# A change to a kernel

A Trainium2 kernel in raw Bass. Each change is traced through the code before it is run; then its result is given, and at the end why.

## The inputs

From the reference program:

~~~python
D_MODEL = 1024
BATCH = 1
SEQ = 256
DEPTH = 2
GRID_W = 64
CTX_LEN = 256
HEAD_DIM = 64
MLA_HEADS = D_MODEL // (2 * HEAD_DIM)
MLA_Q_RANK = 3 * D_MODEL // 8
MLA_KV_RANK = D_MODEL // 4
MLA_NOPE = HEAD_DIM
MLA_ROPE = HEAD_DIM // 2
MLA_QK = MLA_NOPE + MLA_ROPE
MLA_V = HEAD_DIM
NA_HEADS = D_MODEL // (2 * HEAD_DIM)
NA_WIN_ROWS = 8
NA_WIN_COLS = 16
D_IN = MLA_Q_RANK + MLA_KV_RANK + MLA_ROPE + 3 * NA_HEADS * HEAD_DIM
ROPE_THETA = 10000.0
Q_BLOCK = 128
CONV_WIDTH = 31
PEER_HEADS = 8
PEER_N_KEYS = 128
PEER_N_EXPERTS = PEER_N_KEYS * PEER_N_KEYS
PEER_TOPK = 16
PEER_KEY_DIM = 256
PEER_TOKEN_BLOCK = 128
EPS = 1e-6
CHUNK = 64
RMS_EPS = 1e-6
D_FF = 2816
DA_HEADS = 4
DA_HEAD_DIM = 64
DA_V_DIM = 2 * DA_HEAD_DIM
DA_WIDTH = DA_HEADS * DA_V_DIM
ML_HEADS = 4
ML_QK_DIM = 64
ML_V_DIM = 128
ML_WIDTH = ML_HEADS * ML_V_DIM
ML_CONV = 4
ML_QK_COLS = 2 * ML_HEADS * ML_QK_DIM
MIX_WIDTH = DA_WIDTH + ML_WIDTH
SPLIT_IDX = tuple(int(s) for s in np.cumsum(COLS)[:-1])
def setup_inputs(seed=0):
    out = dict(first_inputs(seed))
    for name, value in second_inputs(seed + 1).items():
        if name != "x":
            out[name + "_2"] = value
    return out
def setup_inputs(seed=0):
    import zlib
    import numpy as np
    out = dict(_drawn_inputs(seed))
    spreads = {}
    factors = {'g_norm1': 2.741,
     'mla_g_qa': 8.0,
     'mla_g_kva': 4.627,
     'mla_g_q': 8.0,
     'mla_g_k': 8.0,
     'na_g_q': 8.0,
     'na_g_k': 8.0,
     'na_rpb': 6.724,
     'conv_b_pw1': 18.234,
     'conv_b_ln': 8.297,
     'ml_conv_b_2': 7.95,
     'g_norm2': 3.027,
     'conv_b_dw': 8.0,
     'conv_g_ln': 2.979,
     'conv_b_pw2': 3.104}
    for name, (base, spread) in spreads.items():
        noise = np.random.default_rng([zlib.crc32(name.encode()), seed]).standard_normal(out[name].shape)
        drawn = base * np.exp(spread * noise) if base else spread * noise
        out[name] = jnp.asarray(drawn.astype(out[name].dtype))
    for name, factor in factors.items():
        out[name] = (out[name] * factor).astype(out[name].dtype)
    return out
~~~

## The kernel

This version passes the check below. Parts that the changes do not touch are left out, as marked.

~~~python
import itertools
import math
from collections import namedtuple
from contextlib import ExitStack
import numpy as np
import concourse.bass as bass
from concourse import mybir
F32 = mybir.dt.float32
F32R = mybir.dt.float32r
U32 = mybir.dt.uint32
ALU = mybir.AluOpType
ACT = mybir.ActivationFunctionType
AX_X = mybir.AxisListType.X
P = 128
D = 1024
KC = D // P
T = 256
TB = T // P
# ... lines 19 to 27 left out
FF_TILES = 2816 // P
# ... lines 29 to 39 left out
SLOTS = 4
HALF = D // 2
# ... lines 42 to 48 left out
PICKS = H * TB * TOPK
# ... lines 50 to 91 left out
PHASES = [("ada", 0), ("attn", 0), ("peer", 0), ("conv", 0), ("peer", 1)]
for _l in range(LAYERS):
    PHASES += [("ffn", 2 * _l), ("mix", _l), ("ffn", 2 * _l + 1)]
BLOCKS = [ph for ph in PHASES if ph[0] in ("ffn", "mix")]
Use = namedtuple("Use", "unit first per")
Product = namedtuple("Product", "bank use per on_tile unit ready ready_per")
class Plan:
# ... lines 99 to 126 left out
    def products(self, period, times=1, tiles=None):
# ... lines 128 to 184 left out
        before, plan.bank_set = plan.bank_set, banks
# ... lines 186 to 302 left out
def bass_two_blocks(nc, stream, mod_rows_in, c_rows, x_cols, ctx_cols, cols_in, const_in, tab_attn, tab_mix, rpb_windows, keys_in, gain_rows,
# ... lines 304 to 307 left out
    with ExitStack() as ctx:
        def sb(name, shape, dt=F32):
            return ctx.enter_context(nc.sbuf_tensor(name, shape, dt))
        def sem(name):
            return ctx.enter_context(nc.semaphore(name))
        weights = sb("weights", [P, SLOTS, D])
# ... lines 314 to 331 left out
        ps = ctx.enter_context(nc.psum_tensor("ps", [P, 8, 512], F32))
        h_tok = h_res[:, :, :].rearrange("p c t -> p (c t)").rearrange("p (b n) -> p b n", b=TB)
        x_tok = sq[:, :].rearrange("p (b n) -> p b n", b=TB)
        row_root = sb("row_root", [P, 4, TB])
# ... lines 336 to 340 left out
        def y_tok(b):
            return ps[:, 2 * b:2 * b + 2, :].rearrange("p b n -> p (b n)")
# ... lines 343 to 410 left out
        V = carve([("diags", EARLY_TAPS * P), ("pad", KC * PAD), ("acc", KC * T), ("sg", 4 * T), ("tmp", 2 * T), ("rows", 3 * D)])
# ... lines 412 to 417 left out
        M = carve([("z", 16 * T), ("vd", TB * 512), ("vl", TB * 512), ("tab", 6 * T), ("rt", 2 * 2 * T),
# ... lines 419 to 421 left out
        z = M["z"].rearrange("p (c t) -> p c t", c=16)
        vd = M["vd"].rearrange("p (b n) -> p b n", b=TB)
        vl = M["vl"].rearrange("p (b n) -> p b n", b=TB)
        cos_d, sin_d = M["tab"][:, 0:T], M["tab"][:, T:2 * T]
        da_mask = M["tab"][:, 2 * T:4 * T].rearrange("p (b k) -> p b k", b=TB)
        causal = M["tab"][:, 4 * T:6 * T].rearrange("p (b k) -> p b k", b=TB)
        da_rt = M["rt"].rearrange("p (b c t) -> p b c t", b=2, c=2)
        da_sh = M["sh"].rearrange("p (b c t) -> p b c t", b=AHEAD, c=2)
        da_pr = M["pr"].rearrange("p (b c t) -> p b c t", b=AHEAD, c=2)
# ... lines 431 to 436 stand in the diff
        u_t = M["ut"].rearrange("p (b h) -> p b h", b=TB)
        ml_arg = M["arg"].rearrange("p (b s t) -> p b s t", b=2, s=TB)
        ml_e = M["e"].rearrange("p (b s t) -> p b s t", b=2, s=TB)
        ml_w = M["w"].rearrange("p (b s t) -> p b s t", b=2, s=TB)
        ml_emn = M["emn"].rearrange("p (b t) -> p b t", b=2)
        ml_den = M["den"].rearrange("p (b t) -> p b t", b=2)
        heads = [(P, A["qn"], NOPE, "na_g_q"), (P, A["kn"], NOPE, "na_g_k"), (QK, A["qm"][0:QK, :], QK, "g_q"),
                 (QK, A["km"][0:QK, 0:4 * S2], QK, "g_k"), (QK, A["km"][0:QK, 4 * S2:8 * S2], QK, "g_k")]
        halves = lambda a: [a[:, 0:D], a[:, D:2 * D]]
        c_row = mod_flat[:, 0:D]
        row_ring = halves(A["oT"]) + halves(A["pt"]) + [A["spare"], mod_flat[:, D:2 * D], A["ctx"][:, D:2 * D]]
        late_rows = [V["rows"][:, D * k:D * (k + 1)] for k in range(3)] + \
            [R["uv"][:, D * (TAP_ROWS + k):D * (TAP_ROWS + k + 1)] for k in range(LATE_ROWS - 3)]
# ... lines 450 to 454 left out
        SPLIT_BASE, PART_BASE = {}, {}
        for f in range(2 * LAYERS):
            key = ("ffn", f)
            SPLIT_BASE[key], PART_BASE[key] = 3 * FF_TILES * f, 5 * FF_TILES * f
        A_BASE = {key: KC * place for place, key in enumerate(BLOCKS)}
        PARTS = {key: 5 * FF_TILES for key in PART_BASE}
        slot_loaded = [sem(f"slot_loaded{s}") for s in range(SLOTS)]
        tile_done = [sem(f"tile_done{s}") for s in range(SLOTS)]
        hi_ready = sem("hi_ready")
        lo_first = sem("lo_first")
        part_used = sem("part_used")
# ... lines 466 to 479 left out
        dve_order = sem("dve_order")
# ... lines 481 to 548 left out
        y_first = sem("y_first")
        row_sq = sem("row_sq")
        row_log = sem("row_log")
        rows_rooted = sem("rows_rooted")
        scaled_first = sem("scaled_first")
        scaled_second = sem("scaled_second")
        rows_added = sem("rows_added")
        def value(u, i=0):
            return u.first + u.per * i
        def wait_product(eng, pr, i=0, back=0):
            sems = tile_done if pr.on_tile else bank_ready
# ... lines 560 to 565 left out
        def stream_tile(pl, i, o):
            firsts, body = pl["t_first"], pl["t_body"]
            if o < len(firsts):
                return firsts[o], 0
            k = o - len(firsts)
            return body[k % len(body)], i + k // len(body)
# ... lines 572 to 577 left out
        FEEDS = {k: 8 * (j + 1) for j, k in enumerate(["lat", "ctx", "peer0", "conv", "peer1"])}
        SQUARED = {"peer0": 0, "conv": KC, "peer1": 2 * KC}
        squared = {"peer0": sq[:, :], "conv": R["uv"][:, (TAP_ROWS - 2) * D:TAP_ROWS * D], "peer1": V["pad"][:, 0:KC * T]}
        def scaled_rows(s):
            return x_tok if BLOCKS[s][0] == "ffn" else M["y"].rearrange("p (b n) -> p b n", b=TB)
        def gate_up(s, pr, q, i):
            return ps[:, 0, :] if s and q == 0 and isinstance(i, int) and i == 0 else bank(pr)
        def old_rows(s, b):
            return h_tok[:, b, :] if s else y_tok(b)
# ... lines 587 to 590 left out
        def _(sp):
            sp.dma_start(cols[:, 0:COLS_FIRST], cols_in[:, 0:COLS_FIRST]).then_inc(cols_first, 16)
            def load(slot, before, index):
                if not (isinstance(before, int) and before == 0):
                    sp.wait_ge(tile_done[slot], before)
                sp.dma_start(weights[:, slot:slot + 1, :],
                             stream[bass.ds(index, 1)].rearrange("o p n -> p o n")).then_inc(slot_loaded[slot], 16)
            loads = [x for x in plan.loads if x[2] < n_tiles]
            k = 0
            while k < len(loads):
# ... lines 601 to 612 left out
                if groups > 1 and loads[k][1] == 1:
                    for q in range(SLOTS):
                        slot, use, index = loads[k + q]
# ... lines 616 to 619 left out
                if groups > 1:
                    with sp.Fori(0, groups) as i:
                        for q in range(SLOTS):
                            slot, use, index = loads[k + q]
# ... lines 624 to 626 left out
                for q in range(run):
                    slot, use, index = loads[k + q]
                    load(slot, use - 1, index)
                k += run
            for b in range(TB):
                sp.wait_ge(rows_added, TB * (len(BLOCKS) - 1) + b + 1)
                sp.dma_start(out[:, b, :], h_tok[:, b, :]).then_inc(stored, 16)
            sp.wait_ge(stored, 16 * TB)
        @block.gpsimd
        def _(pool):
# ... lines 637 to 647 left out
            def attn():
# ... lines 649 to 657 left out
                for b in range(TB):
# ... lines 659 to 662 left out
                    pool.tensor_tensor(nb[:, b], nb[:, b], mask.to_broadcast([P, T // GRID_W, H, GRID_W]), ALU.add).then_inc(nb_ready, 1)
                weight_rows(BIAS_AT[-1], EARLY_ROWS)
            def peer(l):
                base = PICKS * l
                for k in range(PICKS):
                    if k % TOPK == 0:
                        pool.wait_ge(expert_ready, CHOICES * l + k // TOPK + 1)
                    if base + k >= PAIR_RING:
                        pool.wait_ge(v_used, base + k - PAIR_RING + 1)
# ... lines 672 to 683 left out
        def _(act):
# ... lines 685 to 732 left out
            def split_high_half(pl, i, o, half):
                t, _ = stream_tile(pl, i, o)
                part = slice(HALF * half, HALF * (half + 1))
                act.activation(w_hi[:, o % 2, part], weights[:, t.unit, part], ACT.Copy).then_inc(hi_ready, 1)
            def split_high(pl, i, o, used):
                t, turn = stream_tile(pl, i, o)
                act.wait_ge(slot_loaded[t.unit], 16 * value(t, turn))
                for half in range(2):
                    used[half]()
                    split_high_half(pl, i, o, half)
            def row_root_of(n, b, row, scale, eps):
                act.activation(x_tok[:, b, :], row, ACT.Square,
                               accum_out=row_root[:, n % 2, b:b + 1]).then_inc(row_sq, 1)
                act.wait_ge(row_sq, TB * n + b + 1)
                root_b = row_root[:, 2 + n % 2, b:b + 1]
                act.activation(root_b, row_root[:, n % 2, b:b + 1], ACT.Ln, scale=scale,
                               bias=const(eps)).then_inc(row_log, 1)
                act.wait_ge(row_log, TB * n + b + 1)
                act.activation(root_b, root_b, ACT.Exp, scale=-0.5).then_inc(rows_rooted, 1)
            def pre_row(s, b):
                if s:
                    act.wait_ge(rows_added, TB * (s - 1) + b + 1)
                else:
                    act.wait_ge(h_turned, 1)
                row_root_of(2 * s, b, old_rows(s, b), 1.0 / D, "eps")
            def scale_last(s):
# ... lines 759 to 768 stand in the diff
                t = PL["mix", l]["t", MIX_SPLIT[o][0], MIX_SPLIT[o][1]]
                part = slice(HALF * half, HALF * (half + 1))
                act.activation(w_hi[:, o % 2, part], weights[:, t.unit, part], ACT.Copy).then_inc(mix_hi, 1)
            def mix_landed(l, o):
                t = PL["mix", l]["t", MIX_SPLIT[o][0], MIX_SPLIT[o][1]]
                act.wait_ge(slot_loaded[t.unit], 16 * value(t))
            def mix_high(l, o):
                mix_landed(l, o)
                for half in range(2):
                    if half and o - 2 < COLUMN_SPLITS:
                        wait_product(act, PL["mix", l][MIX_SPLIT[o - 2]])
                    else:
                        act.wait_ge(mix_used, halves_used(l, o - 2) + half + 1)
                    mix_high_half(l, o, half)
            def open_mix(l):
                act.wait_ge(part_used, PART_BASE["ffn", 2 * l] + PARTS["ffn", 2 * l] - 2)
                mix_landed(l, 0)
                mix_high_half(l, 0, 0)
                mix_high_half(l, 0, 1)
# ... lines 788 to 797 left out
            def start_split(pl, o):
                t, turn = stream_tile(pl, 0, o)
                act.wait_ge(slot_loaded[t.unit], 16 * value(t, turn))
            def open_split(f):
                pl = PL["ffn", f]
                if PART_BASE["ffn", f]:
                    act.wait_ge(part_used, PART_BASE["ffn", f] - 2)
                start_split(pl, 0)
                split_high_half(pl, 0, 0, 0)
                split_high_half(pl, 0, 0, 1)
# ... lines 808 to 814 left out
            def attn():
# ... lines 816 to 850 left out
                act.wait_ge(tile_done[pl["t_vn"][3].unit], pl["t_vn"][3].first)
                for b in range(4):
                    act.activation(vn[:, b, :], ps[:, b, :], ACT.Copy).then_inc(vn_ready, 1)
# ... lines 854 to 894 left out
            def peer(l):
                pl = PL["peer", l]
                key = f"peer{l}"
                base = PICKS * l
# ... lines 899 to 917 left out
                def gelu(first, end):
                    act.wait_ge(dot_done, base + end)
                    act.activation(act_out[:, first:end], act_raw[:, first:end], ACT.Gelu).then_inc(gelu_done, 1)
                def diagonals(n):
                    act.wait_ge(weighed, WEIGHED * l + n + 1)
                    for k in range(SPAN * n, SPAN * (n + 1)):
                        if base + k >= DIAGS:
                            act.wait_ge(v_used, base + k - DIAGS + 1)
# ... lines 926 to 955 left out
                act.wait_ge(v_used, base + PICKS - TOPK)
                for half in range(2):
                    act.activation(y_rows[:, half, :], ps[:, half, :], ACT.Copy).then_inc(y_copied, 1)
            def conv_phase():
# ... lines 960 to 984 left out
                inverse_root(pl["var"], rstd[:, 0, :], D)
# ... lines 986 to 990 left out
            def ffn(f):
                pl = PL["ffn", f]
                l, j = f // 2, f % 2
                s = BLOCKS.index(("ffn", f))
                if s == 0:
                    open_split(f)
# ... lines 997 to 1008 stand in the diff
                gu = pl["gu"]
                base = PART_BASE["ffn", f]
                def silu(q, i):
                    pr = gu[q % 2]
                    wait_product(act, pr, i * 2 + q // 2)
                    act.activation(act_ring[:, q % 2, :], gate_up(s, pr, q, i)[:, 0:T], ACT.Silu).then_inc(act_ready, 1)
                def part(i, n):
                    return lambda: act.wait_ge(part_used, i * 20 + (base + n))
# ... lines 1017 to 1026 left out
                split_high(pl, 0, 2, (part(0, 1), part(0, 2)))
                split_high(pl, 0, 3, (part(0, 3), lambda: wait_product(act, gu[0])))
                silu(0, 0)
                with act.Fori(0, 5) as i:
                    for q in range(4):
# ... lines 1032 to 1054 stand in the diff
                def weights_of(h):
                    pr = pl["spread", h]
                    act.wait_ge(ml_arg_ready, 4 * l + h + 1)
                    taken(act.activation(ml_emn[:, h % 2, :], bank(pr)[:, T:2 * T], ACT.Exp), pr)
                    for n in range(TB):
# ... lines 1060 to 1062 left out
                def values_copy(dst, y0, last):
                    act.wait_ge(mix_used, halves_used(l, MIX_SPLIT.index(last) + 1))
                    for b in range(TB):
                        act.activation(dst[:, b, :], ps[:, y0 + b, :], ACT.Copy).then_inc(v_mix, 1)
# ... lines 1067 to 1106 left out
                for c in range(8):
                    mix_high(l, 7 + c)
                    z_copy(c)
                    if c == 6:
                        act.wait_ge(ml_conv, l + 1)
                        act.activation(M["cv"], M["cv"], ACT.Silu).then_inc(ml_silu, 1)
# ... lines 1113 to 1158 left out
                pair_root(0)
                turn_copy(6)
                turn_copy(7)
                head_copy(3)
# ... lines 1163 to 1170 stand in the diff
                    todo[name](k)
        @block.tensor
        def _(pe):
            def claim(pr, i=0):
                if pr.use > 1:
                    pe.wait_ge(bank_taken[pr.bank], pr.use - 1 + pr.per * i)
            def loaded(t, i=0):
                pe.wait_ge(slot_loaded[t.unit], 16 * value(t, i))
            def finish(ins, pr):
                ins.then_inc(bank_ready[pr.bank], 1)
            def wt(t, k, a=0, b=P):
                return weights[:, t.unit, k * P + a:k * P + b]
            def linear(t, dst, rhs, i=0, start=True, chunks=None, a=0, b=P):
                loaded(t, i)
                for k in range(KC):
                    if chunks is not None:
                        pe.wait_ge(a_ready, chunks - KC + k + 1)
# ... lines 1188 to 1203 left out
            def norm(pr, key):
                pe.wait_ge(squares_ready, NORMS[key] + 1)
                sum_squares(pr, lambda k: sq[:, k * T:(k + 1) * T], KC)
            def ada_block(part, q, i=0):
# ... lines 1208 to 1210 left out
                for m, t in enumerate(tiles[4 * q:4 * q + 4]):
# ... lines 1212 to 1217 left out
                    ins.then_inc(tile_done[t.unit], 1)
# ... lines 1219 to 1240 left out
            def turn(pr, pieces):
# ... lines 1242 to 1245 left out
            def attn():
# ... lines 1247 to 1256 left out
                for m, t in enumerate(pl["t_cq"]):
                    pr = pl["cq"][m]
                    claim(pr)
                    linear(t, bank(pr)[:, 0:T], lat, chunks=FEEDS["lat"] if m == 0 else None) \
                        .then_inc(tile_done[t.unit], 1)
                pe.wait_ge(a_ready, FEEDS["ctx"])
                for m, t in enumerate(pl["t_ckv"]):
                    pr = pl["ckv"][m]
                    claim(pr)
                    linear(t, bank(pr), both).then_inc(tile_done[t.unit], 1)
                t, pr = pl["t_kr"][0], pl["kr"]
                claim(pr)
                linear(t, bank(pr)[NOPE:QK, :], both, b=ROPE).then_inc(tile_done[t.unit], 1)
                for m, t in enumerate(pl["t_qn"]):
                    pr = pl["qn"][m]
                    claim(pr)
                    linear(t, bank(pr)[:, 0:T], lat).then_inc(tile_done[t.unit], 1)
# ... lines 1274 to 1276 left out
                for m, t in enumerate(pl["t_kn"]):
                    pr = pl["kn"][m]
                    claim(pr)
                    linear(t, bank(pr), both).then_inc(tile_done[t.unit], 1)
                head_sums(0)
                for m, t in enumerate(pl["t_vn"]):
# ... lines 1283 to 1291 left out
                    ins.then_inc(tile_done[t.unit], 1)
# ... lines 1293 to 1295 left out
                for j in range(4):
                    pr = pl["qup"][j]
                    claim(pr)
                    for e in range(2):
                        h = 2 * j + e
                        for k, t in enumerate(pl["t_qup"]):
# ... lines 1302 to 1304 left out
                            if h == H - 1:
                                ins.then_inc(tile_done[t.unit], 1)
# ... lines 1307 to 1318 left out
                for b in range(4):
                    pr = pl["vm"][b]
                    claim(pr)
                    for k, t in enumerate(pl["t_kvup"]):
# ... lines 1323 to 1325 left out
                        if b == 3:
                            ins.then_inc(tile_done[t.unit], 1)
# ... lines 1328 to 1343 left out
                for what, i in pl["order"]:
# ... lines 1345 to 1356 left out
                    elif what == "T":
                        pe.wait_ge(probs_ready, i + 1)
                        turn(pr, [(bank(pr)[:, P * k:P * (k + 1)], probs[:, i % AHEAD, P * k:P * (k + 1)], P)
                                  for k in range(4)])
                    else:
# ... lines 1362 to 1364 left out
                        for k in range(4):
                            for e in range(2):
                                ins = pe.matmul(bank(pr)[64 * e:64 * (e + 1), 0:T],
                                                v[:, k, 64 * (hh + e):64 * (hh + e + 1)],
                                                p_turn[(2 * i + e) % 4][:, k, :], start=(k == 0), stop=(k == 3),
                                                skip_group_check=True)
                        finish(ins, pr)
                wait_taken(pe, pl["O", H - 1])
                for m, t in enumerate(pl["t_out"]):
                    pr = pl["out"][m]
                    claim(pr)
                    linear(t, bank(pr)[:, 0:T], lambda k: oT[:, k, :]).then_inc(tile_done[t.unit], 1)
# ... lines 1377 to 1383 stand in the diff
                    for _ in range(SEAM_PRODUCTS):
# ... lines 1385 to 1392 stand in the diff
                                               scaled_rows(s)[:, b, P * c:P * (c + 1)], const("ident"))
                        if b:
                            finish(ins, pr)
            def half_split(half, t, turn, count):
                if half == 0:
                    pe.wait_ge(lo_first, count)
                else:
                    pe.wait_ge(tile_done[t.unit], value(t, turn))
            def first_matrix(pl, i, o, count, dst, chunks=None):
                t, turn = stream_tile(pl, i, o)
                for k in range(KC):
                    if k % 4 == 0:
                        half_split(k // 4, t, turn, count)
                    if chunks is not None:
                        pe.wait_ge(a_lo_ready, chunks + k + 1)
# ... lines 1408 to 1411 left out
                    if k == 3:
                        ins.then_inc(part_used, 1)
                return ins
            def y_rows_of(tb, half, o, b, start):
                at = slice(P * tb, P * (tb + 1))
                cut = slice(HALF * half, HALF * (half + 1))
                for n, (v, w) in enumerate(((v_hi, w_hi), (v_lo, w_hi), (v_hi, w_lo))):
                    ins = pe.matmul(ps[:, 2 * tb + half, :], v[:, b, at], w[:, o % 2, cut],
                                    start=(start and n == 0), stop=False, skip_group_check=True)
                return ins
            def second_matrix(pl, i, o, count, b, start=False):
                t, turn = stream_tile(pl, i, o)
                for half in range(2):
                    half_split(half, t, turn, count)
# ... lines 1426 to 1439 stand in the diff
                def query(h):
                    for t, pr in zip(pl["t_query"][2 * h:2 * h + 2], pl["query"][h]):
                        claim(pr)
                        chunks = FEEDS[f"peer{l}"] if h == 0 and pr is pl["query"][0][0] else None
                        linear(t, bank(pr)[:, 0:T], lambda k: a_in[:, k, :], chunks=chunks) \
                            .then_inc(tile_done[t.unit], 1)
# ... lines 1446 to 1455 left out
                def values(n):
                    b = n % PER_HEAD // PER_CHOICE
                    for k in range(SPAN * n, SPAN * (n + 1)):
                        pe.wait_ge(diag_ready, TURNED * l + k + 1)
                        pe.wait_ge(pair_landed[k % PAIR_RING], landed(l, k))
                        for half in range(2):
                            ins = pe.matmul(ps[:, 2 * b + half, :], diag[:, k % DIAGS, :],
                                            v_part[:, k % PAIR_RING, HALF * half:HALF * (half + 1)],
                                            start=(k == TOPK * b), stop=(k == (TURNED if b == TB - 1 else PICKS - TOPK * (TB - 1 - b)) - 1),
                                            skip_group_check=True)
# ... lines 1466 to 1495 left out
            def conv_phase():
# ... lines 1497 to 1499 left out
                for c, pr in enumerate(pl["pw1"]):
                    claim(pr)
                    for e in range(2):
                        t = pl["t_pw1"][2 * c + e]
                        linear(t, bank(pr)[:, T * e:T * (e + 1)], lambda k: a_in[:, k, :],
                               chunks=FEEDS["conv"] if c + e == 0 else None).then_inc(tile_done[t.unit], 1)
# ... lines 1506 to 1522 left out
                for m, t in enumerate(pl["t_pw2"]):
                    pr = pl["pw2"][m]
                    claim(pr)
                    linear(t, bank(pr)[:, 0:T], lambda k: a_in[:, k, :]).then_inc(tile_done[t.unit], 1)
                    if m:
                        sum_chunk(PL["peer", 1]["norm"], "peer1", m - 1)
                sum_chunk(PL["peer", 1]["norm"], "peer1", KC - 1)
            def ffn(f):
# ... lines 1531 to 1537 stand in the diff
                    pr = gu[q % 2]
                    o = 3 * q - 1 if q else 0
                    if s and q == 0:
                        pe.wait_ge(rows_added, TB * s)
                    else:
                        claim(pr, i * 2 + q // 2)
                    y = gate_up(s, pr, q, i)
                    first_matrix(pl, i, o, i * 12 + (split + o + 1), y[:, 0:T], chunks).then_inc(part_used, 1)
                    finish(first_matrix(pl, i, o + 1, i * 12 + (split + o + 2), y[:, T:2 * T]), pr)
                def second(q, i, o, start=False):
                    pe.wait_ge(w_ready, i * 4 + (base + q + 1))
                    second_matrix(pl, i, o, i * 12 + (split + o + 1), q % 2, start)
                first(0, 0, A_BASE["ffn", f])
                for q in range(4):
                    first(q + 1, 0)
                    if q == 0 and s == 0:
                        pe.wait_ge(h_kept, TB)
                    second(q, 0, 3 * q + 4, q == 0)
                with pe.Fori(1, 5) as i:
                    for q in range(4):
# ... lines 1558 to 1569 stand in the diff
                    else:
                        t = pl["t", MIX_SPLIT[o][0], MIX_SPLIT[o][1]]
                        pe.wait_ge(tile_done[t.unit], value(t))
                def split_columns(what, c):
                    o, pr = MIX_SPLIT.index((what, c)), pl[what, c]
                    dst = bank(pr)[:, 0:T]
                    claim(pr)
                    for k in range(KC):
                        if k % 4 == 0:
                            split_landed(o, k // 4)
                        if o == 0:
                            pe.wait_ge(a_lo_ready, A_BASE["mix", l] + k + 1)
# ... lines 1582 to 1603 left out
                def values_of(what, y0):
                    def part(m):
                        o = MIX_SPLIT.index((what, m))
                        for j in range(2):
# ... lines 1608 to 1610 left out
                            for b in range(TB):
                                at = slice(P * b, P * (b + 1))
                                for n, (a, w) in enumerate(((a_hi, w_hi), (a_lo, w_hi), (a_hi, w_lo))):
                                    ins = pe.matmul(ps[:, y0 + b, :], a[:, k, at], w[:, o % 2, cut],
                                                    start=(k == 0 and n == 0), stop=(k == KC - 1 and n == 2),
                                                    skip_group_check=True)
# ... lines 1617 to 1644 left out
                def scores(i):
# ... lines 1646 to 1648 left out
                    for c, pr in enumerate((pl["S", i], pl["S_second", i])):
# ... lines 1650 to 1653 left out
                def probs_turn(i):
                    pe.wait_ge(da_probs, 8 * l + i + 1)
                    pr = pl["T", i]
                    turn(pr, [(bank(pr)[:, P * k:P * (k + 1)], da_dif[:, i % AHEAD, P * k:P * (k + 1)], P)
# ... lines 1658 to 1663 left out
                    for k in range(TB):
                        ins = pe.matmul(bank(pr)[:, 0:T], vd[:, k, P * i:P * (i + 1)], da_turn[:, i % 2, k, :],
                                        start=(k == 0), stop=(k == TB - 1))
                    finish(ins, pr)
# ... lines 1668 to 1685 stand in the diff
                for what, i in MIX_ORDER:
                    steps[what](i)
            todo = {"ada": ada, "attn": lambda k: attn(), "peer": peer, "conv": lambda k: conv_phase(),
                    "ffn": ffn, "mix": mix}
# ... lines 1690 to 1692 left out
        def _(dve):
            order = {"n": 0, "i": None, "per": 0}
            def link(ins):
                ins.then_inc(dve_order, 1)
                order["n"] += 1
                n = order["n"]
                dve.wait_ge(dve_order, n if order["i"] is None else order["i"] * order["per"] + n)
# ... lines 1700 to 1741 left out
            def ada_rows(part):
# ... lines 1743 to 1745 left out
                done = KC if part == 3 else 0
# ... lines 1747 to 1752 left out
            def split_low_half(key, pl, i, o, half):
                t, _ = stream_tile(pl, i, o)
                period = len(pl["t_body"])
                dve.wait_ge(hi_ready, i * (2 * period) + (2 * (SPLIT_BASE[key] + o) + half + 1))
                part = slice(HALF * half, HALF * (half + 1))
                dve.tensor_tensor(w_lo[:, o % 2, part], weights[:, t.unit, part],
                                  w_hi[:, o % 2, part].bitcast(F32), ALU.subtract) \
                    .then_inc(lo_first if half == 0 else tile_done[t.unit], 1)
# ... lines 1761 to 1777 left out
            def mix_low(l, o):
                for half in range(2):
                    mix_low_half(l, o, half)
            def mix_low_half(l, o, half):
                t = PL["mix", l]["t", MIX_SPLIT[o][0], MIX_SPLIT[o][1]]
                part = slice(HALF * half, HALF * (half + 1))
                dve.wait_ge(mix_hi, 2 * (SPLITS * l + o) + half + 1)
                dve.tensor_tensor(w_lo[:, o % 2, part], weights[:, t.unit, part],
                                  w_hi[:, o % 2, part].bitcast(F32), ALU.subtract) \
                    .then_inc(mix_lo_first if half == 0 else tile_done[t.unit], 1)
            def scale_first(s):
                dve.wait_ge(rows_rooted, TB * 2 * s + 1)
                dve.tensor_scalar(scaled_rows(s)[:, 0, :], old_rows(s, 0), row_root[:, 2, 0:1], None, ALU.mult) \
                    .then_inc(scaled_first, 1)
            def scale_half(s):
# ... lines 1793 to 1805 stand in the diff
            def post_rows(s):
                if s == 0:
                    dve.wait_ge(gains_loaded, 16)
                    dve.wait_ge(h_kept, TB)
# ... lines 1810 to 1819 stand in the diff
                    dve.scalar_tensor_tensor(out=dst(c), in0=src(c), scalar=g(c), in1=r, op0=ALU.mult,
                                             op1=ALU.mult).then_inc(signal, 1)
            def attn():
                pl = PL["attn"]
                apply_norm("lat", pl["norm"][0], lambda c: h_res[:, c, :], lambda c: gain[:, 0, c:c + 1],
                           lambda c: a2[:, c, 0:T], scaled_ready)
                apply_norm("ctx", pl["norm"][1], lambda c: ctx_t[:, c, :], lambda c: gain[:, 1, c:c + 1],
# ... lines 1827 to 1838 left out
                link(dve.tensor_scalar(q_gain[:, 1:2], col("g_q"), exp_scale_m, None, ALU.mult))
# ... lines 1840 to 1917 left out
            def peer(l):
                pl = PL["peer", l]
                base = PICKS * l
# ... lines 1921 to 1937 left out
                def choose(c):
# ... lines 1939 to 1962 left out
                    dve.scalar_tensor_tensor(out=expert[:, TOPK * c:TOPK * (c + 1)], in0=pick[:, 0, b],
                                             scalar=float(NKEY), in1=pick[:, 1, b], op0=ALU.mult,
                                             op1=ALU.add).then_inc(expert_ready, 1)
# ... lines 1966 to 2012 left out
                dve.wait_ge(v_used, base + TURNED)
# ... lines 2014 to 2029 left out
            def conv_phase():
# ... lines 2031 to 2045 left out
                done = [0]
                def taps(chunks, between=()):
                    for j in range(TAPS):
                        for c in chunks:
# ... lines 2050 to 2053 left out
                            else:
                                dve.wait_ge(tap_done, done[0] - len(chunks) + 1)
# ... lines 2056 to 2073 left out
                taken(dve.scalar_tensor_tensor(out=acc, in0=bank(pr)[:, 0:T].unsqueeze(1).to_broadcast([P, KC, T]),
                                               scalar=-1.0 / D, in1=acc, op0=ALU.mult, op1=ALU.add), pr)
# ... lines 2076 to 2083 left out
                for m, pr in enumerate(pl["pw2"]):
                    wait_product(dve, pr)
                    tmp = pw_tmp[:, m % 2, :]
                    taken(dve.tensor_scalar(tmp, bank(pr)[:, 0:T], col("b_pw2", m), mod[:, 1, 16 + m, 0:1], ALU.add,
                                            ALU.mult), pr)
                    wait_taken(dve, pr)
                    dve.tensor_tensor(h_res[:, m, :], h_res[:, m, :], tmp, ALU.add).then_inc(chunk_added, 1)
                    dve.wait_ge(chunk_added, m + 1)
                    if m < 7:
                        row_dots(73 + m, 74 + m)
                ada_rows(3)
            def ffn(f):
# ... lines 2096 to 2108 stand in the diff
                def gated(q, i):
                    pr = gu[q % 2]
                    j = i * 2 + q // 2
                    dve.wait_ge(act_ready, i * 4 + (F_BASE[f] + q + 1))
# ... lines 2113 to 2125 left out
                split_low(("ffn", f), pl, 0, 2)
                split_low(("ffn", f), pl, 0, 3)
                gated(0, 0)
                with dve.Fori(0, 5) as i:
# ... lines 2130 to 2149 stand in the diff
                dve.reduce_sum(small[:, 32:34], tmp, AX_X).then_inc(lam_sum, 1)
                dve.tensor_scalar(small[:, 36:37], col("subln", l), 1.0 - lam_init, None, ALU.mult)
                neg_lam = small[:, 37:38]
                g = lambda k: grow[0:ML_H, k, :]
                def gate_parts():
# ... lines 2155 to 2157 left out
                    dve.tensor_scalar(g(0), bank(pr)[rows, 0:T], col("b_i", l, rows=rows), None, ALU.add)
                    taken(dve.tensor_scalar(g(1), bank(pr)[forget, 0:T], col("b_f", l, rows=forget), None, ALU.add), pr)
# ... lines 2160 to 2163 left out
                    link(dve.memset(g(5), 1.0))
                def gate_sums():
                    dve.wait_ge(gate_ln, l + 1)
                    link(dve.tensor_tensor(g(4), g(4), g(3), ALU.subtract))
                    link(dve.tensor_tensor_scan(g(3), g(5), g(4), 0.0, ALU.mult, ALU.add))
                    link(dve.tensor_tensor(g(6), g(0), g(3), ALU.subtract))
                    link(dve.tensor_tensor_scan(g(9), g(6), g(6), 0.0, ALU.max, ALU.max))
# ... lines 2171 to 2207 left out
                dve.tensor_scalar(g(2), g(2), 1.0, None, ALU.add).then_inc(gate_e1, 1)
# ... lines 2209 to 2231 left out
                def row_max(i):
                    pr, second = pl["S", i], pl["S_second", i]
                    shift = da_sh[:, i % AHEAD]
                    wait_product(dve, pr)
                    wait_product(dve, second)
# ... lines 2237 to 2241 left out
                    wait_taken(dve, second)
# ... lines 2243 to 2252 left out
                def chunk_arguments(h):
                    pr = pl["spread", h]
                    wait_product(dve, pr)
                    dve.tensor_tensor(ml_arg[:, h % 2], bank(pr)[:, 0:T].unsqueeze(1).to_broadcast([P, TB, T]),
                                      causal, ALU.add).then_inc(ml_arg_ready, 1)
# ... lines 2258 to 2315 left out
                row_max(6)
                difference(5)
                row_max(7)
                difference(6)
# ... lines 2320 to 2326 stand in the diff
            for name, k in phases:
                todo[name](k)
def column_tile(w, m):
    part = w[:, P * m:P * (m + 1)]
    out = np.zeros((KC, P, P), np.float32)
    out[:, :, 0:part.shape[1]] = part.reshape(KC, P, -1)
    return out.transpose(1, 0, 2).reshape(P, D)
def gate_columns(w):
    out = np.zeros((D, P), np.float32)
# ... lines 2336 to 2338 left out
def value_tile(w, m):
    return w.reshape(4, 2, P, 512)[m].transpose(1, 0, 2).reshape(P, D)
def wide_tile(w, k):
    out = np.zeros((P, D), np.float32)
    out[:, 0:w.shape[1]] = w[P * k:P * (k + 1)]
    return out
def lay_out_stream(w, n_tiles):
    stream = np.zeros((n_tiles, P, D), np.float32)
# ... lines 2347 to 2361 left out
    for first in (672, 1184):
# ... lines 2363 to 2468 left out
    for half in range(2):
# ... lines 2470 to 2472 left out
    first = np.clip(t % GRID_W - WIN_COLS // 2, 0, GRID_W - WIN_COLS)[:, None]
# ... lines 2474 to 2524 left out
~~~

## The check

Each version is built for the chip and then run in the instruction-level simulator with its race detector on. The run must end, and the outputs must be finite and agree with the reference within bounds. A version can fail by a data race, a semaphore race, a deadlock, NaN or inf, wrong values, a read of memory that it has not written, or a refusal by the build. The simulator fills memory that was never written with NaN and refuses most reads of bytes that still belong to an earlier tile.

## Change 1, to the kernel above

~~~diff
--- before.py
+++ after.py
@@ -431,6 +431,7 @@
         da_dif = M["dif"].rearrange("p (b t) -> p b t", b=AHEAD)
         da_turn = M["pt"].rearrange("p (b k t) -> p b k t", b=2, k=TB)
         gains_post = arena[:, T * NKEY - len(BLOCKS) * D:].rearrange("p (s n) -> p s n", n=D)
+        gained = M["z"][:, 0:TB * D].rearrange("p (b n) -> p b n", b=TB)
         y_t = M["y"].rearrange("p (c t) -> p c t", c=KC)
         conv = M["cv"].rearrange("p (c t) -> p c t", c=4)
         grow = M["g"].rearrange("p (c t) -> p c t", c=10)
@@ -759,10 +760,12 @@
                 act.wait_ge(rows_rooted, TB * (2 * s + 1))
                 act.activation(scaled_rows(s)[:, 1, HALF:D], old_rows(s, 1)[:, HALF:D], ACT.Copy,
                                scale=row_root[:, 2, 1:2]).then_inc(scaled_second, 1)
-            def post_rows(s, done, count, halved):
+            def post_rows(s, done, count, halved, between=None):
                 scale, eps = (4.0 / D, "eps4") if halved else (1.0 / D, "eps")
                 act.wait_ge(y_first, s + 1)
                 row_root_of(2 * s + 1, 0, y_tok(0), scale, eps)
+                if between is not None:
+                    between()
                 act.wait_ge(done, count)
                 row_root_of(2 * s + 1, 1, y_tok(1), scale, eps)
             def mix_high_half(l, o, half):
@@ -997,12 +1000,13 @@
                 if PART_BASE["ffn", f]:
                     act.wait_ge(part_used, PART_BASE["ffn", f])
                 start_split(pl, 1)
+                pre_row(s, 0)
+                pre_row(s, 1)
+                scale_last(s)
                 split_high_half(pl, 0, 1, 0)
-                pre_row(s, 0)
-                split_high_half(pl, 0, 1, 1)
-                pre_row(s, 1)
                 act.preload_act_table(ACT.Silu)
                 split_high_input(("ffn", f), pl, lambda c: col("gains", 48 * l + 32 * j + c))
+                split_high_half(pl, 0, 1, 1)
                 if s == 0:
                     act.wait_ge(y_copied, 2 * TB * LAYERS)
                     act.dma_start(gains_post, gain_rows).then_inc(gains_loaded, 16)
@@ -1032,23 +1036,24 @@
                         step(q, i)
                 step(0, 5)
                 act.preload_act_table_set(ROOT_SET)
-                if s + 1 < len(BLOCKS) and BLOCKS[s + 1][0] == "ffn":
-                    open_split(f + 1)
-                elif s + 1 < len(BLOCKS):
-                    open_mix(BLOCKS[s + 1][1])
-                post_rows(s, part_used, base + PARTS["ffn", f], True)
+                def next_split():
+                    if s + 1 < len(BLOCKS) and BLOCKS[s + 1][0] == "ffn":
+                        open_split(f + 1)
+                    elif s + 1 < len(BLOCKS):
+                        open_mix(BLOCKS[s + 1][1])
+                post_rows(s, part_used, base + PARTS["ffn", f], True, next_split)
             def mix(l):
                 pl = PL["mix", l]
                 place = BLOCKS.index(("mix", l))
                 act.dma_start(M["tab"], tab_mix).then_inc(table_loaded, 16)
                 mix_landed(l, 1)
                 act.wait_ge(part_used, PART_BASE["ffn", 2 * l] + PARTS["ffn", 2 * l])
-                mix_high_half(l, 1, 0)
                 pre_row(place, 0)
-                mix_high_half(l, 1, 1)
                 pre_row(place, 1)
                 scale_last(place)
+                mix_high_half(l, 1, 0)
                 split_high_input(("mix", l), pl, lambda c: col("gains", 48 * l + 16 + c))
+                mix_high_half(l, 1, 1)
                 def z_copy(c):
                     pr = pl["z", c]
                     copy_product(pr, z[:, c, :], bank(pr)[:, 0:T])
@@ -1163,8 +1168,7 @@
                 pair_squares(1)
                 pair_root(1)
                 last = pl["t", "out", 3]
-                open_split(2 * l + 1)
-                post_rows(place, tile_done[last.unit], last.first, False)
+                post_rows(place, tile_done[last.unit], last.first, False, lambda: open_split(2 * l + 1))
             todo = {"ada": ada, "attn": lambda k: attn(), "peer": peer, "conv": lambda k: conv_phase(), "ffn": ffn, "mix": mix}
             for name, k in phases:
                 if name in todo:
@@ -1377,7 +1381,7 @@
                     if m:
                         sum_chunk(PL["peer", 0]["norm"], "peer0", m - 1)
                 sum_chunk(PL["peer", 0]["norm"], "peer0", KC - 1)
-            def turn_rows(s, products, chunks, second):
+            def turn_rows(s, products, chunks):
                 for pr in products:
                     claim(pr)
                 if s:
@@ -1385,8 +1389,8 @@
                         pe.matmul(bank(products[3]), const("ident"), con[:, 0:HALF], start=True, stop=True)
                 for b in range(TB):
                     pe.wait_ge(scaled_first, 2 * s + b + 1)
-                    if b and second:
-                        pe.wait_ge(scaled_second, second)
+                    if b:
+                        pe.wait_ge(scaled_second, s + 1)
                     for j, pr in enumerate(products):
                         for i, c in enumerate(chunks(j)):
                             ins = pe.transpose(bank(pr)[:, T * i + P * b:T * i + P * (b + 1)],
@@ -1426,14 +1430,16 @@
                     for tb in range(TB):
                         ins = y_rows_of(tb, half, o, b, start)
                     ins.then_inc(part_used, 1)
-            def last_matrix(pl, i, o, count, b):
-                t, turn = stream_tile(pl, i, o)
-                for half in range(2):
-                    half_split(half, t, turn, count)
-                    ins = y_rows_of(0, half, o, b, False)
+            def last_matrices(pl, i, outs, counts):
+                for n, o in enumerate(outs):
+                    t, turn = stream_tile(pl, i, o)
+                    for half in range(2):
+                        half_split(half, t, turn, counts[n])
+                        ins = y_rows_of(0, half, o, n, False)
                 ins.then_inc(y_first, 1)
-                for half in range(2):
-                    y_rows_of(1, half, o, b, False).then_inc(part_used, 1)
+                for n, o in enumerate(outs):
+                    for half in range(2):
+                        y_rows_of(1, half, o, n, False).then_inc(part_used, 1)
             def peer(l):
                 pl = PL["peer", l]
                 base = PICKS * l
@@ -1531,7 +1537,7 @@
                 pl = PL["ffn", f]
                 s = BLOCKS.index(("ffn", f))
                 base = W_BASE["ffn", f]
-                turn_rows(s, pl["norm"], lambda j: (j, j + 4), 0)
+                turn_rows(s, pl["norm"], lambda j: (j, j + 4))
                 gu = pl["gu"]
                 split = SPLIT_BASE["ffn", f]
                 def first(q, i, chunks=None):
@@ -1558,12 +1564,11 @@
                         first(q + 1, i)
                         second(q, i, 3 * q + 4)
                 first(1, 5)
-                second(0, 5, 4)
                 pe.wait_ge(w_ready, 5 * 4 + (base + 2))
-                last_matrix(pl, 5, 5, 5 * 12 + (split + 6), 1)
+                last_matrices(pl, 5, (4, 5), (5 * 12 + (split + 5), 5 * 12 + (split + 6)))
             def mix(l):
                 pl = PL["mix", l]
-                turn_rows(BLOCKS.index(("mix", l)), pl["norm"], lambda j: (j, j + 4), l + 1)
+                turn_rows(BLOCKS.index(("mix", l)), pl["norm"], lambda j: (j, j + 4))
                 def split_landed(o, half):
                     if half == 0:
                         pe.wait_ge(mix_lo_first, SPLITS * l + o + 1)
@@ -1668,18 +1673,22 @@
                 def pair_sum(c):
                     pe.wait_ge(y_sq, 4 * l + SUB_ORDER.index(c) + 1)
                     sum_squares(pl["sub", c], lambda k: sq[:, 512 * c:512 * (c + 1)], 1)
+                def output_block(k, b):
+                    t = pl["t", "out", k]
+                    loaded(t)
+                    for half in range(2):
+                        ins = pe.matmul(ps[:, 2 * b + half, :], y_t[:, k, P * b:P * (b + 1)],
+                                        weights[:, t.unit, HALF * half:HALF * (half + 1)],
+                                        start=(k == 4), stop=(k == 3), skip_group_check=True)
+                    return ins
                 def output(k):
                     pe.wait_ge(y_ready, 4 * l + SUB_ORDER.index(k // 2) + 1)
-                    t = pl["t", "out", k]
-                    loaded(t)
-                    for b in range(TB):
-                        for half in range(2):
-                            ins = pe.matmul(ps[:, 2 * b + half, :], y_t[:, k, P * b:P * (b + 1)],
-                                            weights[:, t.unit, HALF * half:HALF * (half + 1)],
-                                            start=(k == 4), stop=(k == 3), skip_group_check=True)
-                        if k == 3 and b == 0:
-                            ins.then_inc(y_first, 1)
-                    ins.then_inc(tile_done[t.unit], 1)
+                    held = (k,) if k not in (2, 3) else () if k == 2 else (2, 3)
+                    ins = output_block(k, 0)
+                    if k == 3:
+                        ins.then_inc(y_first, 1)
+                    for m in held:
+                        output_block(m, 1).then_inc(tile_done[pl["t", "out", m].unit], 1)
                 steps = {"gate": gate, "z": project, "rope": rope, "u": gate_turn, "vl": values_of("vl", 2),
                          "vd": values_of("vd", 0), "spread": spread, "qk": chunk_scores, "num": numerator,
                          "S": scores, "T": probs_turn, "O": head, "sub": pair_sum, "out": output}
@@ -1793,13 +1802,12 @@
                 dve.wait_ge(rows_rooted, TB * (2 * s + 1))
                 dve.tensor_scalar(scaled_rows(s)[:, 1, 0:HALF], old_rows(s, 1)[:, 0:HALF], row_root[:, 2, 1:2],
                                   None, ALU.mult).then_inc(scaled_first, 1)
-            def scale_rest(s):
-                dve.wait_ge(rows_rooted, TB * (2 * s + 1))
-                dve.tensor_scalar(scaled_rows(s)[:, 1, :], old_rows(s, 1), row_root[:, 2, 1:2], None, ALU.mult) \
-                    .then_inc(scaled_first, 1)
-            def open_split(f):
-                for half in range(2):
+            def open_low(s, half):
+                kind, f = BLOCKS[s]
+                if kind == "ffn":
                     split_low_half(("ffn", f), PL["ffn", f], 0, 0, half)
+                else:
+                    mix_low_half(f, 0, half)
             def keep_rows():
                 for b in range(TB):
                     dve.tensor_copy(h_tok[:, b, :], y_tok(b)).then_inc(h_kept, 1)
@@ -1810,10 +1818,11 @@
                 else:
                     dve.wait_ge(rows_added, TB * s)
                 for b in range(TB):
+                    dve.wait_ge(row_sq, TB * (2 * s + 1) + b + 1)
+                    link(dve.tensor_tensor(gained[:, b, :], y_tok(b), gains_post[:, s, :], ALU.mult))
                     dve.wait_ge(rows_rooted, TB * (2 * s + 1) + b + 1)
-                    link(dve.scalar_tensor_tensor(out=x_tok[:, b, :], in0=y_tok(b), scalar=row_root[:, 3, b:b + 1],
-                                                  in1=gains_post[:, s, :], op0=ALU.mult, op1=ALU.mult))
-                    dve.tensor_tensor(h_tok[:, b, :], h_tok[:, b, :], x_tok[:, b, :], ALU.add).then_inc(rows_added, 1)
+                    dve.scalar_tensor_tensor(out=h_tok[:, b, :], in0=gained[:, b, :], scalar=row_root[:, 3, b:b + 1],
+                                             in1=h_tok[:, b, :], op0=ALU.mult, op1=ALU.add).then_inc(rows_added, 1)
             def apply_norm(key, pr, src, g, dst, signal):
                 r = inverse(key, pr)
                 for c in range(KC):
@@ -2096,13 +2105,13 @@
                 pl = PL["ffn", f]
                 l, j = f // 2, f % 2
                 s = BLOCKS.index(("ffn", f))
-                if s == 0:
-                    open_split(f)
+                open_low(s, 0)
                 scale_first(s)
-                split_low_half(("ffn", f), pl, 0, 1, 0)
-                scale_rest(s)
-                split_low_half(("ffn", f), pl, 0, 1, 1)
+                open_low(s, 1)
+                scale_half(s)
                 split_low_input(("ffn", f), pl, lambda c: col("gains", 48 * l + 32 * j + c))
+                for half in range(2):
+                    split_low_half(("ffn", f), pl, 0, 1, half)
                 if s == 0:
                     keep_rows()
                 gu = pl["gu"]
@@ -2130,20 +2139,17 @@
                     for q in range(4):
                         step(q, i)
                 step(0, 5)
-                if s + 1 < len(BLOCKS) and BLOCKS[s + 1][0] == "ffn":
-                    open_split(f + 1)
-                elif s + 1 < len(BLOCKS):
-                    mix_low(BLOCKS[s + 1][1], 0)
                 post_rows(s)
             def mix(l):
                 pl = PL["mix", l]
                 lam_init = 0.8 - 0.6 * math.exp(-0.3 * l)
                 place = BLOCKS.index(("mix", l))
+                open_low(place, 0)
                 scale_first(place)
-                mix_low_half(l, 1, 0)
+                open_low(place, 1)
                 scale_half(place)
-                mix_low_half(l, 1, 1)
                 split_low_input(("mix", l), pl, lambda c: col("gains", 48 * l + 16 + c))
+                mix_low(l, 1)
                 lam = col("lam", 256 * l, 256).rearrange("p (g e n) -> p g e n", g=2, e=2)
                 tmp = small[:, 96:224].rearrange("p (g n) -> p g n", g=2)
                 link(dve.tensor_tensor(tmp, lam[:, :, 0, :], lam[:, :, 1, :], ALU.mult))
@@ -2320,7 +2326,6 @@
                 pair_norm(0)
                 difference(7)
                 pair_norm(1)
-                open_split(2 * l + 1)
                 post_rows(place)
             todo = {"ada": ada, "attn": lambda k: attn(), "peer": peer, "conv": lambda k: conv_phase(),
                     "ffn": ffn, "mix": mix}
~~~

### Trace

1. Hunks in order.
 - `gained` is a new view of the first 2·1024 columns of `M["z"]`.
 - ACT `post_rows` gains `between`.
 - ACT ffn and mix openings are reordered, and ffn now calls `scale_last`. The next block's opening split runs between post rows 0 and 1.
 - PE `turn_rows` waits `scaled_second` at `s + 1` in every block.
 - `last_matrices` replaces `second(0,5,4)` plus `last_matrix`.
 - The mix output holds row block 1 of tiles 2 and 3.
 - DVE `open_low` moves the opening low halves after `post_rows`, and `scale_half` replaces `scale_rest`.
 - DVE `post_rows` multiplies by gains into `gained`, then by root with the add into `h_tok`.

2. Counts of `scaled_first` and `scaled_second`. DVE does `scale_first` and `scale_half` once per block, so block s brings `scaled_first` to 2s+2, and PE waits 2s+b+1. ACT now runs `scale_last` in ffn as well as mix, one increment per block. PE's wait of s+1 is therefore 1 at s=0, 2 at s=1 (mix 0, formerly l+1=1) and 6 at s=5. The counts match.

3. Is the split row 1 legal? DVE writes columns 0:HALF and ACT writes HALF:D of `scaled_rows(s)[:, 1]`, both after `rows_rooted` reaches TB(2s+1), so both of ACT's Squares into `x_tok` have finished. For s=0 the source is `y_tok(1)`: columns 0:512 are bank 2, columns 512:1024 bank 3. DVE on bank 2 and ACT on bank 3 do not collide. `scale_first` reads banks 0 and 1 after ACT's Square of row 0.

4. At s=0, could `keep_rows` on DVE read bank 3 while ACT's `scale_last` still reads it? `keep_rows` comes after `split_low_half(..., 0, 1, half)`, which waits `hi_ready` at 3 and 4. ACT issues those increments after `scale_last` on a strict FIFO queue. A second chain exists too: PE's transposes for b=1 wait `scaled_second` ≥ 1, and the high input that ACT forms before the fourth `hi_ready` increment comes from those transposed products. So `keep_rows` follows the completed scale.

5. `last_matrices`, i=5. Old increments of `part_used` in the tail: two from `second`, two from `last_matrix`. New: outs (4,5) times two halves, four. The block total stays 110. PE order is now row block 0 of o=4 (halves 0,1), row block 0 of o=5, `y_first`, then row block 1 of o=4 (increments 107 and 108) and of o=5 (109 and 110). `open_split` waits base+110−2 = 108, at which every read of `w_hi[:, 0]` and `w_lo[:, 0]` is finished, since matmuls complete in program order. Slot 1 is rewritten only after `part_used` ≥ `PART_BASE`, that is 110.
 - The operand index n equals the old b (0 for o=4, 1 for o=5).
 - The `w_ready` wait of 20+base+2 covers the dropped base+1 wait.
 - `counts` 60+split+5 and 60+split+6 equal the old values.

6. Can the tail deadlock? PE now waits for o=5's low half before o=4's row block 1. ACT's split of o=5 needs slot 1, freed by o=3 (`first(1,5)`), and o=4 needs slot 0, freed by o=2. Neither needs the four late increments. The body of `step` is partly left out, but no tile follows o=5. ACT's `next_split` comes after the Square on `y_first`, and waits on PE work that needs nothing further from ACT. No cycle appears.

7. Opening low halves moved after DVE's `post_rows`. That function waits `row_sq` and `rows_rooted` from ACT. ACT between rows waits `part_used` and `slot_loaded` of the next tile 0. Tile 0's slot is freed by an earlier tile's `tile_done`, not by tile 0's own low split. ACT's next wait, `start_split(pl, 1)` or `mix_landed(l, 1)`, concerns the next tile in a ring of four slots, so it does not need tile 0 released; the load table itself is left out. Counts: `open_low` for ffn waits `hi_ready` 2·SPLIT_BASE+half+1, for mix `mix_hi` 2·SPLITS·l+half+1. ACT produces them in the same order as before: (0,0), (0,1), (1,0), (1,1).

8. Does the reordered opening stall PE? DVE runs `split_low_input` before the o=1 low halves. The input needs transposes, which besides `claim` need only the two scale semaphores, signalled earlier. ACT puts `split_high_half(…,1,1)` after the input, and DVE asks for it after the input. The activation tables are safe too: `preload_act_table(ACT.Silu)` comes after both roots, and only Copy is used around it.

9. Mix output. For k=2, block 0 is issued and nothing is held out. For k=3, block 0 then `y_first`, then block 1 of m=2 and m=3, each with its own `tile_done`. Every tile still gets one increment, and banks 2 and 3 still accumulate with start at k=4 and stop at m=3. Weight tile 2 stays in its slot until its increment. `post_rows` waits `tile_done` of tile 3, the last PE write. The start of `open_split(2l+1)` on ACT requires a slot that the four-slot ring frees from an earlier output tile; out 2 and 3 are also released without any wait on ACT, as block 1 follows directly.

10. DVE `post_rows`. `row_sq` ≥ TB(2s+1)+b+1: for s=0, b=0 this is 3, matching ACT's n=1, b=0. So ACT's Square has left banks 2b and 2b+1 before DVE reads them; for b=0 PE is writing only banks 2 and 3. The multiply has one PSUM input. `gained` is read after `link`, so the same-engine read waits. The root is read after `rows_rooted`. The final `h_tok` update is in place element by element, and its readers (ACT pre_row, PE bank 0, SP store) wait `rows_added`. Arithmetic: y·gain·root + h, same value as before.

11. Is `M["z"]` free at that moment? In mix, PE's reads of z precede `y_first` in PE order and ACT's writes of z precede its Square, which the DVE wait follows. The next `z_copy` on ACT comes after `pre_row`, which waits the `rows_added` given by the last read of `gained`. `gains_post` takes 6·1024 columns at the arena's end, and z is the head of `carve`. Whether an ffn buffer such as `v_hi`, still read by PE in row block 1, aliases z is decided by left-out lines; the printed ones show no overlap.

12. Removed names. DVE `open_split` and `scale_rest` have no printed caller left, nor has `last_matrix`. `mix_low` is called with o=1 only, o=0 being done by `open_low`. `x_tok` loses DVE's post write; ACT remains its only post writer, and PE reads of it precede.

13. Weighing: no count, bank or order failed. The riskiest new access is the `gained` write over z while PE finishes row block 1, closed by the `row_sq` wait and the later `rows_added` wait. The residual doubt lies in the unseen arena carving and load table. The forecast is a pass.

Verdict before the run: it passes the check (chance of passing: 82 in 100).

### Result

The version passed the check.

## Why change 1 passed

A near version failed with a data race:

~~~text
PsumBankConflict: PSUM bank conflict (core 0): Activation READ(ps) and the earlier DVE READ(ps) both use PSUM bank 0, partitions 0-31, and nothing orders them: the earlier instruction is DVE instruction #2556 and engine Activation is only synchronized with DVE instructions through #2555.
Prior Instruction I-19621 : DVE TensorTensor wait:S[y_first]>=1 out=[dt.float32@arena_set:[[32768, 128], [1, 1024]]] in=[dt.float32@ps_set:[[4096, 128], [1, 1024]], dt.float32@arena_set+26624:[[32768, 128], [1, 1024]]] op=AluOpType.mult  update:S[dve_order]++1
[cut]
~~~

From that version to this one:

~~~diff
--- before.py
+++ after.py
@@ -1812,5 +1812,5 @@
                 for b in range(TB):
                     dve.tensor_copy(h_tok[:, b, :], y_tok(b)).then_inc(h_kept, 1)
-            def post_rows(s, done, count):
+            def post_rows(s):
                 if s == 0:
                     dve.wait_ge(gains_loaded, 16)
@@ -1819,8 +1819,5 @@
                     dve.wait_ge(rows_added, TB * s)
                 for b in range(TB):
-                    if b == 0:
-                        dve.wait_ge(y_first, s + 1)
-                    else:
-                        dve.wait_ge(done, count)
+                    dve.wait_ge(row_sq, TB * (2 * s + 1) + b + 1)
                     link(dve.tensor_tensor(gained[:, b, :], y_tok(b), gains_post[:, s, :], ALU.mult))
                     dve.wait_ge(rows_rooted, TB * (2 * s + 1) + b + 1)
@@ -2143,5 +2140,5 @@
                         step(q, i)
                 step(0, 5)
-                post_rows(s, part_used, PART_BASE["ffn", f] + PARTS["ffn", f])
+                post_rows(s)
             def mix(l):
                 pl = PL["mix", l]
@@ -2330,6 +2327,5 @@
                 difference(7)
                 pair_norm(1)
-                last = pl["t", "out", 3]
-                post_rows(place, tile_done[last.unit], last.first)
+                post_rows(place)
             todo = {"ada": ada, "attn": lambda k: attn(), "peer": peer, "conv": lambda k: conv_phase(),
                     "ffn": ffn, "mix": mix}
~~~

The change moves the gain product ahead of the root, so without a wait on ACT, DVE could read `y_tok(b)` in PSUM while ACT is still squaring the same row: `row_root_of` runs `act.activation(x_tok[:, b, :], row, ACT.Square, ...)` on the same banks. In the old form DVE read `y_tok(b)` only after `rows_rooted`, which follows the Square. The line that keeps the early read right is `dve.wait_ge(row_sq, TB * (2 * s + 1) + b + 1)`: the Square itself carries `.then_inc(row_sq, 1)`, so DVE enters the two banks only after ACT has left them. For s=0 the values are 3 and 4.

The near version waited there for `y_first` at s + 1, and for `done` in row 1. Those are PE's signals; ACT waits for the same ones. Its message shows exactly that: "DVE TensorTensor wait:S[y_first]>=1", op mult, reading `ps`, against an "Activation READ(ps)" on bank 0, with nothing ordering them. The ACT line is cut, but in the printed code the Square of row 0 is the only ACT read of bank 0 placed directly behind the wait for `y_first`. Two reads by different engines are enough: the Trainium skill's PSUM page states that ScalarE and VectorE reads of one bank and quadrant raise the collision, reads against reads included. Message and skill agree.

The trace in hindsight. The forecast was right. Step 10 decided it: 3 = 2·(0+1)+0+1 is the second Square row pair's first increment, and the wait puts ACT's read before DVE's. Step 13 names the write to `gained` as riskiest and cites `row_sq`; the access that the near version broke was the PSUM read of step 10.

No step that carries the verdict is false, but two side remarks are. Step 12 says that `mix_low` is called with o=1 only; that holds for the printed calls alone, since PE's `split_landed` waits `mix_lo_first` at `SPLITS * l + o + 1` for the later splits too, and only `mix_low_half` is printed as raising it, so further calls must stand in left-out lines. Step 10 lists "PE bank 0" among the readers of `h_tok`; PE waits `rows_added` there in order to write bank 0, which DVE has been reading. Its "same value as before" holds only up to rounding, because gain and root are now multiplied in the other order. Steps 6, 7, 9 and 11 leaned on left-out code: the `step` body, the load table and slot ring, and the arena carving. The pass settles these for the simulator: no deadlock, and no reported overlap of `gained` with a live buffer. A chip run: not run.

To carry over. When a change moves an engine's PSUM read earlier, check that it waits on the other reader's own completion and not only on the matmul's signal that released both, because two engines reading one bank and quadrant already collide.
